# A change to a kernel

A Trainium2 kernel in raw Bass. Each change is traced through the code before it is run; then its result is given, and at the end why.

## The inputs

From the reference program:

~~~python
D_MODEL = 2048
BATCH = 1
SEQ = 256
DEPTH = 1
CHUNK = 64
EPS = 1e-6
N_MOD = 9
D_FF = 5632
SSD_D_INNER = 2048
SSD_HEAD_DIM = 64
SSD_HEADS = SSD_D_INNER // SSD_HEAD_DIM
SSD_GROUPS = 8
SSD_STATE = 128
SSD_CONV = 4
SSD_XBC = SSD_D_INNER + 2 * SSD_GROUPS * SSD_STATE
ATT_HEADS = 16
ATT_KV_HEADS = 4
ATT_HEAD_DIM = 128
ATT_WIDTH = ATT_HEADS * ATT_HEAD_DIM
ATT_KV_WIDTH = ATT_KV_HEADS * ATT_HEAD_DIM
IDX_HEADS = 16
IDX_HEAD_DIM = 64
TOPK_MAX = 256
Q_BLOCK = 128
ALIBI_MAX_BIAS = 8.0
N_BRANCH = 2
IN_SPLITS = (SSD_D_INNER, SSD_XBC, SSD_HEADS, ATT_WIDTH, ATT_KV_WIDTH, ATT_KV_WIDTH,
             IDX_HEADS * IDX_HEAD_DIM, IDX_HEAD_DIM, IDX_HEADS, N_BRANCH * D_MODEL)
D_IN_PROJ = sum(IN_SPLITS)
kernel_name = 'hybrid_ssd_dsa_macaron_block'
~~~

The reference program's inputs, by name, type and shape:

~~~text
x: float32 [1, 256, 2048]
c: float32 [1, 2048]
positions: int32 [1, 256]
w_ada: float32 [1, 2048, 18432]
b_ada: float32 [1, 18432]
norm_ffn1: float32 [1, 2048]
ffn1_w1: float32 [1, 2048, 5632]
ffn1_w3: float32 [1, 2048, 5632]
ffn1_w2: float32 [1, 5632, 2048]
norm_mix: float32 [1, 2048]
w_in: float32 [1, 2048, 14448]
ssd_conv_w: float32 [1, 4, 4096]
ssd_conv_b: float32 [1, 4096]
ssd_dt_bias: float32 [1, 32]
ssd_a_log: float32 [1, 32]
ssd_d: float32 [1, 32]
ssd_norm: float32 [1, 2048]
q_norm: float32 [1, 128]
k_norm: float32 [1, 128]
w_br_ssd: float32 [1, 2048, 2048]
w_br_att: float32 [1, 2048, 2048]
w_out: float32 [1, 2048, 2048]
norm_ffn2: float32 [1, 2048]
ffn2_w1: float32 [1, 2048, 5632]
ffn2_w3: float32 [1, 2048, 5632]
ffn2_w2: float32 [1, 5632, 2048]
~~~

## The kernel

This version passes the check below. Parts that the changes do not touch are left out, as marked.

~~~python
from contextlib import ExitStack
import numpy as np
import concourse.bass as bass
from concourse import mybir
F32 = mybir.dt.float32
F32R = mybir.dt.float32r
I32 = mybir.dt.int32
ALU = mybir.AluOpType
ACT = mybir.ActivationFunctionType
AX = mybir.AxisListType
P = 128
T = 256
HALF = T // P
D = 2048
KT = D // P
FF = 5632
NB = 512
FBLK = FF // NB
QB = D // NB
UNIT = 2 * NB
UPB = KT // 2
RAW = 4
SPLIT = 4
# ... lines 24 to 29 left out
ADA_COLS = 1024
# ... lines 31 to 35 left out
ADA_FIRST = 4
ADA_SHARE = (1, 4, 7)
N_SHARE = len(ADA_SHARE)
ADA_PEELED = (0, 2)
ADA_TRIP = 2
# ... lines 41 to 49 left out
ADA_MERGE = ADA_MIX + ADA_MIXED
# ... lines 51 to 87 left out
def build(nc, x, c, positions, w_ada, b_ada, norm_ffn1, ffn1_w1, ffn1_w3, ffn1_w2, norm_mix, w_in,
# ... lines 89 to 95 left out
    def region(size):
        at = base[0]
# ... lines 98 to 101 left out
    w_hi = place("w_hi", region(SPLIT * UNIT * 4), [SPLIT, UNIT], F32R)
    w_lo = place("w_lo", region(SPLIT * UNIT * 4), [SPLIT, UNIT], F32R)
# ... lines 104 to 110 left out
    vecT = place("vecT", region(114 * 4), [114])
# ... lines 112 to 170 left out
    c_row = place("c_row", at_temp + 39 * KB + 64, [P])
# ... lines 172 to 225 left out
    gates = (gate_ffn, gate_mix, gate_ffn)
# ... lines 227 to 237 left out
    h_dram = nc.dram_tensor("h_spill", (P, HALF, D), F32).ap()
    psum = ctx.enter_context(nc.psum_tensor("psum", [P, 8, NB], F32))
    def sem(name):
        return ctx.enter_context(nc.semaphore(name))
    raw_in = [sem(f"raw_in{k}") for k in range(RAW)]
    hi_ready = sem("hi_ready")
    split_ready = sem("split_ready")
    unit_done = sem("unit_done")
# ... lines 246 to 252 left out
    fold_step = sem("fold_step")
    fold_summed = sem("fold_summed")
    ada_summed = sem("ada_summed")
# ... lines 256 to 263 stand in the diff
    cols_ready = sem("cols_ready")
    cact_ready = sem("cact_ready")
    squares = sem("squares")
# ... lines 267 to 295 left out
    gate_turned = sem("gate_turned")
    gate_copied = sem("gate_copied")
    gate_out = sem("gate_out")
# ... lines 299 to 304 stand in the diff
    pair_read = [sem("pair_read0"), sem("pair_read1")]
    pos_in = sem("pos_in")
# ... lines 307 to 313 stand in the diff
    xs_blocked = sem("xs_blocked")
    xs_stored = sem("xs_stored")
    xs_moved = sem("xs_moved")
# ... lines 317 to 353 left out
    dist_ready = sem("dist_ready")
    sq_ready = sem("sq_ready")
    head_sums = sem("head_sums")
# ... lines 357 to 365 stand in the diff
    logits_ready = sem("logits_ready")
    exp_done = sem("exp_done")
    inv_ready = sem("inv_ready")
# ... lines 369 to 387 left out
    MIX = FFN_UNITS
    FRONT = MIX + 2 * UPB
    FRONT_COLS = SSD_H + G0 - KI0
    FRONT_KT = KT // 2
    FRONT_UNITS = range(FRONT, FRONT + 2)
# ... lines 393 to 420 left out
    SET_START = (0, 16, 32, 48, 64)
# ... lines 422 to 444 left out
    ADDED = [(0, at_unit["w3", 1, 5], 4), (1, at_unit["w1", 2, 5], 4), (0, at_unit["w3", 1, 7], 4),
# ... lines 446 to 479 left out
    def early_source(n):
# ... lines 481 to 484 left out
        return rows_cols(w1 if w == "w1" else w3, 2 * P * u, slice(block * NB, (block + 1) * NB))
# ... lines 486 to 489 left out
    BLOCK = 3 * UPB
    SECOND = 2 * UPB
    PEELED = (len(EARLY), FIRST + SECOND + BLOCK)
# ... lines 493 to 498 stand in the diff
        return w[row:row + 2 * P, cols].rearrange("(k p) n -> p k n", p=P)
    def blocked(o):
        f, i = divmod(o.n0, FBLK)
# ... lines 502 to 507 left out
        before = sum(1 for i in range(o.n0) if not blocked(At(i)))
        return At(before) if blocked(o) else o + (before - o.n0)
    def span(start, size):
        return slice(start, start + size) if isinstance(start, int) else bass.ds(start, size)
    def ffn_sources(f, first, i):
        w1, w3, w2 = ffn_w[f]
        if first:
            cols = (slice(0, NB), slice(0, NB), slice(NB, 2 * NB))
            return [rows_cols((w1, w3, w1)[w], 2 * P * j, cols[w]) for w, j in FIRST_ORDER]
        w2_rows = w2[span(i * NB, NB), :]
        cols = span((i + 1) * NB, NB)
# ... lines 519 to 526 left out
        cols = slice((FBLK - 1) * NB, FBLK * NB)
# ... lines 528 to 543 left out
    def ada_slot(m):
        first, merge, ffn2 = ADA_FIRST * KT, ADA_MERGE * KT, ADA_FFN2 * KT
# ... lines 546 to 553 left out
        before = landed + ((ffn2 - merge) // 2 if slot >= 2 else 0)
# ... lines 555 to 572 left out
    def ada_unit_after(where, w):
        if where in (0, 1):
            at = [ada_at(where, i) for i in range(ADA_PEELED[where] * KT)]
        elif where == "trip":
            at = [i * 5 // 4 for i in range(ADA_TRIP * KT)]
        elif where == "merge":
            at = [1 + 2 * i for i in range(KT)]
        else:
            at = [1 + i * 7 // 4 for i in range(KT)]
        return at.index(w) if w in at else None
# ... lines 583 to 592 left out
    BATCHES = ((ADA_FIRST, ADA_MIX), (ADA_MIX, ADA_FFN2), (ADA_FFN2, N_ADA))
# ... lines 594 to 606 left out
    def by_bands(half, src=aT_raw):
# ... lines 608 to 610 left out
    def _(sp):
        def load_unit(n, source):
            s = n.slot(RAW)
            if n.n0 >= RAW:
                sp.wait_ge(split_ready, n.count(plus=1 - RAW))
            sp.dma_start(as2(raw[:, s, :]), source).then_inc(raw_in[s], 16)
        def load_ada(m, source):
            slot, _, free = ada_slot(m)
            if free is not None:
                sp.wait_ge(ada_used, free)
            sp.dma_start(ada_row(slot), source).then_inc(ada_in[slot], 16)
        sp.dma_start(h[:], x[0].rearrange("(s p) d -> p s d", p=P)).then_inc(x_in, 16)
        for u in range(LATE[0]):
            if u < RAW:
                sp.wait_ge(ada_used, ada_own(FIRST_UNITS_AFTER[u]))
            load_unit(At(u), early_source(u))
        for f in range(2):
# ... lines 628 to 632 left out
            for u, source in enumerate(peeled):
# ... lines 634 to 636 left out
                if i is not None:
                    e, k = divmod(i, KT)
                    e += (ADA_FIRST, ADA_FFN2)[f]
                    if f and i == 0:
                        sp.wait_ge(unit_done, n)
# ... lines 642 to 659 left out
            for n in range(MIX, M0):
                for g in range(GROUPS):
                    if n == ssd_start[g] - 2:
                        if g == 0:
                            sp.wait_ge(cum_stored, 16)
                        if g >= 2:
                            sp.wait_ge(seg_ready, g - 1)
                        sp.dma_start(cum_spread[:, g % 2], cum_dram[4 * g:4 * g + 4, :].rearrange("(o r) n -> o r n", o=1)
                                     .broadcast_to((P, 4, T))).then_inc(cum_in[g % 2], 16)
                if n in FRONT_UNITS:
# ... lines 670 to 672 left out
                    sp.wait_ge(split_ready, n + 1 - RAW)
# ... lines 674 to 684 left out
            sp.wait_ge(o_done, HEADS)
            with sp.Fori(0, QB - 2) as trip:
                for u, source in enumerate(merge_sources(1, trip)):
# ... lines 688 to 691 left out
            gate_cols = [slice(base + (QB - 1) * NB, base + QB * NB) for base in (G0, G0 + D)]
            last = slice((QB - 1) * NB, QB * NB)
            quarter = {b: ffn_w2_sources(w_out[0][b * NB:(b + 1) * NB, :]) for b in (QB - 2, QB - 1)}
            closing = (block_sources(w_in[0], gate_cols[0]) + block_sources(w_in[0], gate_cols[1])
                       + block_sources(w_br_ssd[0], last) + block_sources(w_br_att[0], last)
                       + [quarter[b][2 * q + k] for b, q in MIX_CLOSING for k in range(2)])
            for u, source in enumerate(closing):
# ... lines 699 to 702 left out
        for q in range(QB):
            cols = slice(q * NB, (q + 1) * NB)
            to = out[0].rearrange("(s p) d -> p s d", p=P)[:, :, cols]
            if q < QB - 1:
# ... lines 707 to 716 stand in the diff
        nc.gpsimd.memset(upper[:], 1.0).then_inc(consts, 1)
        nc.gpsimd.memset(ones[:], 1.0).then_inc(consts, 1)
        nc.gpsimd.memset(mhalf[:], -0.5).then_inc(consts, 1)
# ... lines 720 to 731 left out
        def inverse_root(dst, mid, src, size, signal):
            nc.gpsimd.tensor_scalar(mid, src, 1.0 / size, EPS, ALU.mult, ALU.add).then_inc(mean_ready, 1)
# ... lines 734 to 745 left out
        def load_first(m):
# ... lines 747 to 759 left out
            for r, source in enumerate(sources):
                size = ADA_COLS // len(sources)
                dst = ada_row(slot)[:, r * size:(r + 1) * size].rearrange("p (c n) -> p c n", c=2)
                pool.dma_start(dst, source).then_inc(first_in[slot], 16)
        def move_merged(b):
# ... lines 765 to 767 left out
            for to in range(BANDS):
                pool.dma_start(mT_raw[32 * to:32 * (to + 1)],
                               act_dram[:, to, :].rearrange("(b c) n -> c b n", b=BANDS)).then_inc(merged_moved, 16)
        def bands_to(dst, src, moved):
            for to in range(BANDS):
                pool.dma_start(dst[32 * to:32 * (to + 1)], src[:, to, :].rearrange("(b c) n -> c b n", b=BANDS)).then_inc(moved, 16)
        def move_act(o):
# ... lines 775 to 778 left out
            for to in range(BANDS):
                pool.dma_start(aT_raw[32 * to:32 * (to + 1)],
                               act_dram[:, to, :].rearrange("(b c) n -> c b n", b=BANDS)).then_inc(act_moved, 16)
# ... lines 782 to 795 left out
        for n in range(MIX, M1):
# ... lines 797 to 813 left out
            for i, b in enumerate([at_block["k"]] + [at_block["q"] + j for j in range(4)]):
# ... lines 815 to 826 left out
    @block.scalar
    def _(act):
        done = [0]
# ... lines 830 to 836 stand in the diff
                         (ssd_conv_b, 32), (q_norm, 1), (k_norm, 1)):
            rows(vecs[row:row + count, :], v[0].rearrange("(r n) -> r n", n=P))
            row += count
# ... lines 840 to 846 left out
        def cast(n):
            act.wait_ge(raw_in[n.slot(RAW)], n.count(each=RAW, plus=1) * 16)
            if n.n0 >= SPLIT:
                act.wait_ge(unit_done, n.count(plus=1 - SPLIT))
            size = UNIT
            if n.per == 0 and n.n0 in FRONT_UNITS:
                act.wait_ge(front_in[n.n0 - FRONT], 16)
                size = FRONT_KT * FRONT_COLS
            nc.scalar.activation(w_hi[:, n.slot(SPLIT), 0:size], raw[:, n.slot(RAW), 0:size], ACT.Copy).then_inc(hi_ready, 1)
# ... lines 856 to 867 left out
        def square(f, q):
            cols = slice(q * NB, (q + 1) * NB)
            for half in range(HALF):
                if f and q == QB - 1:
                    act.wait_ge(half_ready, f) if half == 0 else act.wait_ge(h_ready, f * QB)
# ... lines 873 to 926 left out
        def keep(i):
            act.wait_ge(unit_done, KEPT_TO[i] + 1)
# ... lines 929 to 933 left out
        def silu(o, bank=0):
            act.wait_ge(prod_ready, o.count()) if o.n0 else None
            nc.scalar.activation(silu_a[:], psum[:, bank:bank + HALF, :], ACT.Silu).then_inc(silu_ready, 1)
        def moved_hi(o, n):
            act.wait_ge(act_moved, moves(o).count(plus=1) * 16 * BANDS)
            act.wait_ge(unit_done, n.count())
# ... lines 940 to 942 left out
        def act_hi(o, bank=4, dst=aT_hi):
# ... lines 944 to 946 left out
        def early():
            for n in range(SPLIT, len(EARLY)):
# ... lines 949 to 957 left out
                if n - 3 == at_unit["w1", 0, 7]:
                    act.wait_ge(unit_done, n - 2)
# ... lines 960 to 963 left out
                if n - 3 == at_unit["w1", 1, 7]:
                    act.wait_ge(unit_done, n - 2)
# ... lines 966 to 969 left out
        def ffn(f):
# ... lines 971 to 974 left out
            else:
                cast_units(n0 + W1_DONE + LAG)
                act.wait_ge(unit_done, n0 + W1_DONE)
                silu(At(o0))
            def second(n, o):
                for u in range(SECOND):
                    cast_units(n.n0 + u + 1)
                    if u == 4:
                        act.wait_ge(unit_done, n.n0)
# ... lines 984 to 986 left out
            def hidden(n, o):
                for u in range(BLOCK):
# ... lines 989 to 996 left out
                    if u == UPB - 1 + LAG:
                        act.wait_ge(unit_done, (n + UPB).count())
# ... lines 999 to 1008 left out
            for u in range(2 * UPB):
# ... lines 1010 to 1014 left out
                if u == UPB - 1 + LAG:
                    act.wait_ge(unit_done, n + UPB)
# ... lines 1017 to 1026 left out
        def close_tail(f, n):
            cast_units(n + 12)
            for q in range(QB):
                if q < QB - 1:
                    act.wait_ge(h_ready, (f - 1) * QB + q + 1)
                square(f, q)
                if f == 1 and q == QB - 1:
                    act.dma_start(h_dram, h[:]).then_inc(h_spilled, 16)
# ... lines 1035 to 1048 left out
        def conv_in(b):
            act.wait_ge(unit_done, end[b])
# ... lines 1051 to 1077 left out
        def conv_silu(b):
# ... lines 1079 to 1081 left out
            first = 0 if kind[b] == "xs" else 4 * i
            nc.scalar.activation(dst[:, first:first + 4, :], conv[:], ACT.Silu).then_inc(conv_out, 1)
# ... lines 1084 to 1095 left out
        def z_out(b):
            i = WBLOCKS[b][1]
            act.wait_ge(unit_done, end[b])
# ... lines 1099 to 1101 left out
        def front_copy():
            act.wait_ge(unit_done, FRONT_END)
# ... lines 1104 to 1116 left out
        def qi_out(b):
            i = WBLOCKS[b][1]
            act.wait_ge(unit_done, end[b])
# ... lines 1120 to 1122 left out
            ins.then_inc(pair_read[b % 2], 1)
        def v_out(b):
            act.wait_ge(unit_done, end[b])
# ... lines 1126 to 1132 stand in the diff
                act.wait_ge(head_sums, i)
            for half in range(HALF):
                ins = nc.scalar.activation(sq[:, half, :], psum[:, pair(b) + half, :], ACT.Square)
            ins.then_inc(sq_ready, 1)
        def k_out():
            act.wait_ge(head_turned, 1)
            act.wait_ge(h_spilled, 16)
            for j in range(2):
                ins = nc.scalar.activation(kT_hi[:, 2 * j:2 * j + 2, :], psum[:, 5 + j, :].rearrange("p (k t) -> p k t", k=2),
                                           ACT.Copy, scale=vecT[:, 113:114])
            ins.then_inc(head_ready, 1)
        def q_out(i, j):
            act.wait_ge(head_turned, 1 + 2 * i + j + 1)
            act.wait_ge(q_scale_ready, 1)
            nc.scalar.activation(qT_hi[:, 2 * j:2 * j + 2, :], psum[:, 7, :].rearrange("p (k t) -> p k t", k=2),
                                 ACT.Copy, scale=q_scale[:, 0:1]).then_inc(head_ready, 1)
# ... lines 1149 to 1193 left out
        def gate_out(n, b, which):
            act.wait_ge(unit_done, n.count())
# ... lines 1196 to 1211 left out
        def mixer():
# ... lines 1213 to 1286 left out
                    gate_out(At(M2 + UPB), b, 0)
                if u == 18:
                    gate_out(At(M2 + 2 * UPB), b, 1)
# ... lines 1290 to 1296 stand in the diff
        norm_first()
        ffn(0)
        norm(1)
# ... lines 1300 to 1303 left out
    def _(dve):
        done = [0]
        def sub(n):
            dve.wait_ge(hi_ready, n.count(plus=1))
            size = FRONT_KT * FRONT_COLS if n.per == 0 and n.n0 in FRONT_UNITS else UNIT
            nc.vector.tensor_tensor(w_lo[:, n.slot(SPLIT), 0:size], raw[:, n.slot(RAW), 0:size],
                                    w_hi[:, n.slot(SPLIT), 0:size], ALU.subtract).then_inc(split_ready, 1)
        def sub_units(upto):
            while done[0] < upto:
                sub(At(done[0]))
                done[0] += 1
        def ada_add(m, k):
# ... lines 1316 to 1323 left out
            else:
                dve.wait_ge(ada_used, m.count())
                nc.vector.scalar_tensor_tensor(out=acc[:], in0=src, scalar=cact[:, k:k + 1], in1=acc[:],
                                               op0=ALU.mult, op1=ALU.add).then_inc(ada_used, 1)
        def ada_acc_of(e):
            return ada_acc[e.n0 % 2 if ADA_FIRST <= e.n0 < ADA_MIX or e.n0 >= ADA_FFN2 else 0]
        def fold(e, which=range(ADA_COLS // FOLD_COLS)):
# ... lines 1331 to 1333 left out
            at = e + -BATCHES[i][0]
            where = fold_s[:, at.n0, :] if e.per == 0 else fold_s[:, bass.ds(at.trip * at.per + at.n0, 1), :]
            dve.wait_ge(ada_used, At((e.n0 + 1) * KT, e.per * KT, e.trip).count())
            for c in which:
# ... lines 1338 to 1342 left out
                nc.vector.tensor_reduce(dst, fold_tmp[:].rearrange("p (b r) -> p b r", r=FOLD), AX.X, ALU.add).then_inc(fold_step, 1)
        def mods_out(i, bank):
            e, last = BATCHES[i]
            cols = slice(8 * e, 8 * last)
            dve.wait_ge(fold_summed, i + 1)
            nc.vector.tensor_tensor(modT[:, cols], psum[:, bank, 0:8 * (last - e)], badaT[:, cols],
                                    ALU.add).then_inc(mod_ready, last - e)
        def mod_first(e):
# ... lines 1351 to 1354 left out
            nc.vector.tensor_tensor(both(modT), psum[:, 4 + e % 2, 0:2 * count].rearrange("p (c k) -> p c k", c=2),
                                    both(badaT), ALU.add).then_inc(mod_ready, 1)
            dve.wait_ge(mod_ready, e + 1)
            part = slice(tile, tile + count)
# ... lines 1359 to 1374 stand in the diff
            dve.wait_ge(pos_ready, 1)
            nc.vector.tensor_scalar(pos_row[:], pos_row[:], 6, None, ALU.arith_shift_right)
            nc.vector.tensor_scalar(pos_col[:], pos_col[:], 6, None, ALU.arith_shift_right).then_inc(pos_ready, 1)
# ... lines 1378 to 1380 left out
        def sum_squares(f):
            dve.wait_ge(squares, QB * (f + 1))
            nc.vector.tensor_reduce(row_sums[:], ssum[:], AX.X, ALU.add).then_inc(sums_ready, 1)
        dve.wait_ge(cact_ready, 1)
        def ada_first(m):
# ... lines 1386 to 1395 left out
            size = ADA_COLS // each
# ... lines 1397 to 1430 left out
        def lo(f, j):
# ... lines 1432 to 1462 left out
        def plain_shift():
            dve.wait_ge(shift_hi, 1)
            nc.vector.tensor_tensor(xu_lo[:, :, SHIFT], twice(modT[:, mod_cols(3)]), xu_hi[:, :, SHIFT],
                                    ALU.subtract).then_inc(shift_lo, 1)
        def plain_lo(j):
            dve.wait_ge(uhi_ready, j + 1)
            nc.vector.tensor_tensor(xu_lo[:, 2 * j:2 * j + 2, 0:T], xT_raw[:, 2 * j:2 * j + 2, :],
                                    xu_hi[:, 2 * j:2 * j + 2, 0:T], ALU.subtract).then_inc(ulo_ready, 1)
# ... lines 1471 to 1473 left out
        def plain_scale():
            dve.wait_ge(unit_done, end[0])
# ... lines 1476 to 1490 left out
        def norm(f):
            first = (0, MIX, ffn_base[1])[f]
# ... lines 1493 to 1495 left out
            nc.vector.tensor_scalar(rbase[:], row_sums[:], 1.0 / D, EPS, ALU.mult, ALU.add).then_inc(row_mean, 1)
# ... lines 1497 to 1517 left out
        def prod(o, n, bank=2):
            dve.wait_ge(unit_done, n.count())
# ... lines 1520 to 1534 left out
        def act_lo(o, bank=4, hi=aT_hi, lo=aT_lo):
            dve.wait_ge(ahi_ready, o.count(plus=1))
            nc.vector.tensor_tensor(lo[:], psum[:, bank:bank + 2, :].rearrange("p b (k t) -> p (b k) t", k=2),
                                    hi[:], ALU.subtract).then_inc(alo_ready, 1)
        def y_add(o, q, n, banks=(6, 4, 6, 4)):
            bank = banks[q]
            dve.wait_ge(unit_done, n.count())
# ... lines 1542 to 1546 left out
            nc.vector.tensor_tensor(y[:, :, cols], psum[:, bank:bank + HALF, :], y[:, :, cols], ALU.add).then_inc(y_added, 1)
        def add_kept(count):
            i, last, bank = ADDED[count]
            dve.wait_ge(unit_done, last + 1)
# ... lines 1551 to 1553 left out
            nc.vector.tensor_tensor(kept(i), psum[:, bank:bank + HALF, :], kept(i), ALU.add).then_inc(part_added, 1)
# ... lines 1555 to 1577 left out
        def ffn(f):
# ... lines 1579 to 1662 left out
            sub_units(n + 2)
            prod(At(o + 1), At(n))
            sub_units(n + 4)
# ... lines 1666 to 1669 left out
            sub_units(n + 10)
            close_all(2 * f, n, adds, 0.5)
        def close_all(k, n, adds, factor):
            gates_done[0] = k * (QB + 1)
            for q in range(2):
# ... lines 1675 to 1680 stand in the diff
            if k == 0:
                plain_shift()
                for j in range(3):
                    plain_lo(j)
                sub_units(MIX + 2)
                plain_lo(3)
                sub_units(MIX + 3)
            close_quarter(k, n, adds, factor)
            if k == 0:
                plain_lo(4)
                sub_units(MIX + 4)
                plain_lo(5)
        gates_done = [0]
        def gate_of(k, q):
            return gates[k][:, q:q + 1, :].broadcast_to((P, HALF, NB))
        def gate_step(k, q, factor):
            cols = slice(q * NB, (q + 1) * NB)
            nc.vector.scalar_tensor_tensor(out=y[:, :, cols], in0=gate_of(k, q), scalar=factor, in1=y[:, :, cols],
                                           op0=ALU.mult, op1=ALU.mult).then_inc(gated, 1)
            gates_done[0] += 1
            dve.wait_ge(gated, gates_done[0])
            return nc.vector.tensor_tensor(h[:, :, cols], h[:, :, cols], y[:, :, cols], ALU.add)
        def gate_quarter(k, n, adds, q, factor):
            y_add(At(adds + q), q, At(n + (6, 8, 12)[q]), CLOSING_BANK)
# ... lines 1705 to 1717 stand in the diff
            bank = CLOSING_BANK[q]
            dve.wait_ge(unit_done, n + 2 * UPB)
            dve.wait_ge(gated, gates_done[0])
            for half in range(HALF):
                ins = nc.vector.scalar_tensor_tensor(out=y[:, half, cols], in0=gates[k][:, q, :], scalar=factor,
                                                     in1=psum[:, bank + half, :], op0=ALU.mult, op1=ALU.mult)
                ins.then_inc(last_gated, 1) if half == 0 else ins.then_inc(y_added, 1)
            dve.wait_ge(last_gated, k + 1)
            nc.vector.tensor_tensor(h[:, 0, cols], h[:, 0, cols], y[:, 0, cols], ALU.add).then_inc(half_ready, 1)
            dve.wait_ge(y_added, adds + q + 1)
            nc.vector.tensor_tensor(h[:, 1, cols], h[:, 1, cols], y[:, 1, cols], ALU.add).then_inc(h_ready, 1)
        def pair(b):
            return 2 * (b % 2)
        def conv_tap(b, j):
# ... lines 1732 to 1735 left out
            for k in range(4):
# ... lines 1737 to 1739 left out
                nc.vector.scalar_tensor_tensor(out=conv[:, k, :], in0=padded[:, b % 2, k, j:j + T],
                                               scalar=convT[:, col:col + 1], in1=conv[:, k, :],
                                               op0=ALU.mult, op1=ALU.add).then_inc(taps, 1)
        def xs_bands(b):
            i = WBLOCKS[b][1]
            dve.wait_ge(conv_out, b + 1)
            dve.wait_ge(h_spilled, 16)
# ... lines 1747 to 1784 left out
        def cum_out():
# ... lines 1786 to 1789 left out
            nc.vector.tensor_tensor(acum[:, 2, :], psum[:, 4, 64:96], acum[:, 0, :], ALU.add).then_inc(acum_ready, 1)
# ... lines 1791 to 1822 left out
        def ssd_gate(g):
# ... lines 1824 to 1834 left out
            nc.vector.tensor_tensor(yg2[:], psum[:, 7, :].rearrange("p (s n) -> p s n", s=2), yg[:], ALU.add).then_inc(y_step, 1)
            dve.wait_ge(y_step, 4 * g + 3)
            nc.vector.tensor_tensor(yg2[:, 1, :], yg2[:, 1, :], y_far[:].rearrange("p k d -> p (k d)"), ALU.add).then_inc(y_step, 1)
# ... lines 1838 to 1849 left out
        def y_lo_out(g):
            dve.wait_ge(y_hi, g + 1)
            for k in range(2):
                for half in range(HALF):
                    ins = nc.vector.scalar_tensor_tensor(out=y_tokens(yT_lo, 2 * g + k)[:, half], in0=y_bands(k)[:, half],
                                                         scalar=vecT[:, 64 + 2 * g + k:65 + 2 * g + k],
                                                         in1=y_tokens(yT_hi, 2 * g + k)[:, half],
                                                         op0=ALU.mult, op1=ALU.subtract)
            ins.then_inc(y_lo, 1)
        def head_sum(i):
            dve.wait_ge(sq_ready, i + 1)
            nc.vector.tensor_reduce(h_sum[:], sq[:].rearrange("p s (k d) -> p (s k) d", d=HD), AX.X, ALU.add).then_inc(head_sums, 1)
        def head_norm(i, b):
# ... lines 1863 to 1865 left out
            for half in range(HALF):
                r = h_rstd[:, 4 * half:4 * half + 4].rearrange("p (k o) -> p k o", o=1).broadcast_to((P, 4, HD))
                ins = nc.vector.tensor_tensor(qn[:, half, :].rearrange("p (k d) -> p k d", k=4),
# ... lines 1869 to 1888 stand in the diff
                                    ALU.subtract).then_inc(p_lo_ready, 1)
        def index_add(j):
            dve.wait_ge(rel_ready, j + 1)
            for e in range(2):
                for half in range(HALF):
# ... lines 1894 to 1897 left out
                    else:
                        dve.wait_ge(score_step, i - 1)
                        ins = nc.vector.scalar_tensor_tensor(out=score[:, half, :], in0=rel[:, e, half, :],
                                                             scalar=wi[:, half, head:head + 1], in1=score[:, half, :],
                                                             op0=ALU.mult, op1=ALU.add)
# ... lines 1903 to 1930 left out
        def top_out():
# ... lines 1932 to 1935 left out
            nc.vector.tensor_tensor(dist[:], dist[:], score[:], ALU.add).then_inc(dist_ready, 1)
        def logits_out(a):
# ... lines 1938 to 1943 left out
            nc.vector.scalar_tensor_tensor(out=probs[:, a % 2], in0=dist[:], scalar=-slope,
                                           in1=psum[:, 5, :].rearrange("p (s t) -> p s t", s=2),
                                           op0=ALU.mult, op1=ALU.add).then_inc(logit_step, 1)
# ... lines 1947 to 1955 left out
        def o_lo_out(a):
            dve.wait_ge(o_hi, a + 1)
            nc.vector.tensor_tensor(oT_lo[:, a, :], psum[:, 4, 0:T], oT_hi[:, a, :], ALU.subtract).then_inc(o_lo, 1)
        def merge_ssd(n, b):
            dve.wait_ge(unit_done, n.count())
# ... lines 1961 to 1964 left out
        def merge_att(n, b):
            dve.wait_ge(unit_done, n.count())
# ... lines 1967 to 1972 left out
            nc.vector.tensor_tensor(sg0[:], sg0[:], sg1[:], ALU.add).then_inc(merged, 1)
# ... lines 1974 to 1990 left out
        def mixer():
            for n in range(MIX, M1):
# ... lines 1993 to 2032 left out
                if n == s + 2:
                    admit()
                if n - s in ROUNDS_AT:
# ... lines 2036 to 2042 stand in the diff
                        logits_out(a)
                    if n == att_slot[a] + 4:
                        probs_norm(a)
# ... lines 2046 to 2105 left out
    def _(pe):
        def turn(dst, src, rows_=P):
            return nc.tensor.transpose(dst, src, ident[0:rows_, 0:rows_])
        def unit(n, hi, lo, kt, bank, first, last):
            pe.wait_ge(split_ready, n.count(plus=1))
            s = n.slot(SPLIT)
            for half in range(HALF):
                toks = slice(half * P, (half + 1) * P)
                for k in range(2):
                    whi, wlo = w_hi[:, s, k * NB:(k + 1) * NB], w_lo[:, s, k * NB:(k + 1) * NB]
                    o = psum[:, bank + half, :]
                    a, b = first and k == 0, last and k == 1
                    nc.tensor.matmul(o, hi[:, kt + k, toks], whi, start=a, stop=False)
# ... lines 2119 to 2124 stand in the diff
            pe.wait_ge(fold_w_ready, P // FOLD + 1)
            pe.wait_ge(fold_step, 1 + 2 * (ADA_COLS // FOLD_COLS) * (last - ADA_FIRST))
            for g in range(P // FOLD):
# ... lines 2128 to 2131 left out
        def turn_act(o, bank=4):
            pe.wait_ge(prod_ready, o.count(plus=1))
            for k in range(4):
                for half in range(HALF):
                    ins = turn(psum[:, bank + k // 2, (k % 2) * T + half * P:(k % 2) * T + (half + 1) * P],
# ... lines 2137 to 2141 left out
        def share(m):
            e = set_of(m)
            i = m - SET_START[e]
            first = m == min(a for a in ADA_SHARE if set_of(a) == e)
            if first:
# ... lines 2147 to 2150 left out
            for j in range(8):
                ins = nc.tensor.matmul(psum[:, 4 + e % 2, j:j + 1], ada_row(slot)[:, j * P:(j + 1) * P], cact[:, i:i + 1],
                                       start=first and j == 0, stop=False, skip_group_check=True)
            ins.then_inc(ada_taken, 1)
        def warm_up(count):
            pe.wait_ge(x_in, 16)
            for _ in range(count):
# ... lines 2158 to 2164 stand in the diff
        turn(psum[:, 0, 128:256], convs[:])
        turn(psum[:, 0, 256:384], badas[:, 0, :])
        turn(psum[:, 0, 384:400], badas[0:16, 1, :], 16).then_inc(rows_turned, 1)
        def turn_x(f, j, src):
            bank = turn_bank(f, j)
            for k in range(2):
                for half in range(HALF):
                    ins = turn(psum[:, bank, k * T + half * P:k * T + (half + 1) * P],
                               src[:, half, (2 * j + k) * P:(2 * j + k + 1) * P])
            ins.then_inc(xn_turned, 1)
        def sum_first(e):
            last = SET_START[e + 1]
            count = SET_TILES[e][1]
            pe.wait_ge(ada_used, last if e == SETS - 1 else ada_own(last))
# ... lines 2179 to 2181 left out
            for j in range(8):
                at = j % (2 * count)
                ins = nc.tensor.matmul(psum[:, 4 + e % 2, at:at + 1], ada_acc[e % 2][:, j * P:(j + 1) * P], ones[:, 0:1],
# ... lines 2185 to 2199 left out
        def turn_h(f, j):
            pe.wait_ge(h_ready, (f - 1) * QB + j // 2 + 1)
# ... lines 2202 to 2222 left out
        def early():
            pe.wait_ge(staged, UPB)
            for n, (w, block, u) in enumerate(EARLY):
# ... lines 2226 to 2237 left out
                first, last = early_ends(n)
# ... lines 2239 to 2280 left out
        def ffn(f):
# ... lines 2282 to 2348 left out
            for i, (block, q) in enumerate(CLOSING):
                last = block == FBLK - 1
                hi, lo = (aT2_hi, aT2_lo) if last else (aT_hi, aT_lo)
# ... lines 2352 to 2360 left out
                if q >= 2 and not last:
                    pe.wait_ge(y_added, adds + q - 1)
                for k in range(2):
                    if f == 0 and 10 <= 2 * i + k < 14:
# ... lines 2365 to 2370 stand in the diff
                        turn_gate((2, 8)[f], GATE_BANK[2 * f])
        def fm_unit(n, kt, bank, first, last):
            pe.wait_ge(split_ready, n + 1)
            s = n % SPLIT
            for j in range(4):
                o = psum[:, bank + j // 2, (j % 2) * T:(j % 2 + 1) * T]
                for k in range(2):
                    cols = slice(k * NB + j * P, k * NB + (j + 1) * P)
                    a, b = first and k == 0 and j % 2 == 0, last and k == 1
                    nc.tensor.matmul(o, w_hi[:, s, cols], xT_hi[:, kt + k, :], start=a, stop=False, skip_group_check=True)
                    nc.tensor.matmul(o, w_hi[:, s, cols], xT_lo[:, kt + k, :], start=False, stop=False, skip_group_check=True)
                    ins = nc.tensor.matmul(o, w_lo[:, s, cols], xT_hi[:, kt + k, :], start=False, stop=b, skip_group_check=True)
            ins.then_inc(unit_done, 1)
        def plain_unit(n, kt, first, last):
            pe.wait_ge(split_ready, n + 1)
            s = n % SPLIT
            wide = slice(0, T + 2)
# ... lines 2388 to 2395 left out
            ins.then_inc(unit_done, 1)
        def front_unit(n):
            pe.wait_ge(split_ready, n + 1)
# ... lines 2399 to 2406 left out
            ins.then_inc(unit_done, 1)
        def turn_gate(chunk, bank):
            turn(psum[0:KT, bank, 0:P], modT[:, mod_cols(chunk)]).then_inc(gate_turned, 1)
        def plain(o, a, b, first=True, last=True):
# ... lines 2411 to 2436 left out
        def index(j):
# ... lines 2438 to 2444 left out
            for half in range(HALF):
                for e in range(2):
                    rows = slice(64 * e, 64 * e + 64)
                    ins = plain(psum[:, 5 + e, half * T:(half + 1) * T], qiT[rows, j, half * P:(half + 1) * P], kiT[rows, :])
            ins.then_inc(index_done, 1)
        def turn_heads(heads, bank):
            for i, k in enumerate(heads):
                for half in range(HALF):
                    ins = turn(psum[:, bank, i * T + half * P:i * T + (half + 1) * P], qn[:, half, k * HD:(k + 1) * HD])
# ... lines 2454 to 2456 left out
            pe.wait_ge(rel_ready, 8)
            turn_heads((0, 1), 5)
            turn_heads((2, 3), 6).then_inc(head_turned, 1)
# ... lines 2460 to 2476 stand in the diff
                plain(o, qT_hi[:, m, toks], kT_hi[:, g, :], True, False)
                plain(o, qT_hi[:, m, toks], kT_lo[:, g, :], False, False)
                ins = plain(o, qT_lo[:, m, toks], kT_hi[:, g, :], False, True)
            ins.then_inc(logits_done, 1)
        def turn_probs(a):
# ... lines 2482 to 2484 left out
            for k in range(2):
                for half in range(HALF):
                    ins = turn(psum[:, 6, k * T + half * P:k * T + (half + 1) * P], probs[:, a % 2, half, k * P:(k + 1) * P])
# ... lines 2488 to 2517 left out
        def mixer():
# ... lines 2519 to 2592 left out
            for i, (b, q) in enumerate(MIX_CLOSING):
                last = b == QB - 1
                hi, lo = (mT2_hi, mT2_lo) if last else (mT_hi, mT_lo)
# ... lines 2596 to 2613 left out
        def merge_unit(n, part, u, reads):
# ... lines 2615 to 2620 left out
            hi, lo = ((xT_hi, xT_lo), (xT_hi, xT_lo), (yT_hi, yT_lo), (oT_hi, oT_lo))[part]
# ... lines 2622 to 2659 left out
~~~

## The check

Each version is built for the chip and then run in the instruction-level simulator with its race detector on. The run must end, and the outputs must be finite and agree with the reference within bounds. A version can fail by a data race, a semaphore race, a deadlock, NaN or inf, wrong values, a read of memory that it has not written, or a refusal by the build. The simulator fills memory that was never written with NaN and refuses most reads of bytes that still belong to an earlier tile. The race detector takes semaphore waits and drains, with what follows from them, as order. Queue order serves between TensorE's matmuls and transposes, except in the row-tile case below; on another engine it does not order a compute instruction's write after an earlier compute instruction's read, whatever the distance. It also counts as data races, when nothing orders them, two engines on one PSUM bank and 32-partition quadrant, reads included; two matmuls from different row tiles of one tiling mode into one bank and quadrant; and two Pool instructions in which different Q7 cores both read or both write the same 16 partitions, the cores being counted from each operand's start partition. A wait on an engine's compute instruction covers its earlier compute instructions. Most reads of SBUF or PSUM bytes last written under another tensor's name are refused, padding included.

## Change 1, to the kernel above

~~~diff
--- before.py
+++ after.py
@@ -256,8 +256,6 @@
     mod_ready = sem("mod_ready")
     rows_in = sem("rows_in")
     c_in = sem("c_in")
-    c_turned = sem("c_turned")
-    c_ready = sem("c_ready")
     x_in = sem("x_in")
     consts = sem("consts")
     rows_turned = sem("rows_turned")
@@ -299,6 +297,7 @@
     gate_ready = sem("gate_ready")
     gated = sem("gated")
     last_gated = sem("last_gated")
+    piece_done = sem("piece_done")
     half_ready = sem("half_ready")
     h_ready = sem("h_ready")
     stored = sem("stored")
@@ -307,7 +306,6 @@
     pos_ready = sem("pos_ready")
     q_scale_ready = sem("q_scale_ready")
     h_spilled = sem("h_spilled")
-    h_loaded = sem("h_loaded")
     pads = sem("pads")
     taps = sem("taps")
     conv_out = sem("conv_out")
@@ -357,9 +355,7 @@
     head_rstd = sem("head_rstd")
     head_turned = sem("head_turned")
     head_ready = sem("head_ready")
-    k_lo_ready = sem("k_lo_ready")
-    q_lo_ready = sem("q_lo_ready")
-    v_hi_ready = sem("v_hi_ready")
+    head_lo = sem("head_lo")
     p_lo_ready = sem("p_lo_ready")
     logits_done = sem("logits_done")
     logit_step = sem("logit_step")
@@ -493,6 +489,7 @@
     BODY = 2 * BLOCK
     CLOSING = [(9, 0), (9, 1), (10, 0), (10, 1), (9, 2), (10, 2), (9, 3), (10, 3)]
     CLOSING_BANK = (6, 4, 6, 4)
+    PIECES_OUT = ((0, 0, NB, 4), (1, 0, NB // 2, 5), (1, NB // 2, NB // 2, 0))
     MIX_CLOSING = [(o - FBLK + QB, q) for o, q in CLOSING]
     mod_cols = lambda chunk: slice(chunk * KT, (chunk + 1) * KT)
     def rows_cols(w, row, cols):
@@ -707,10 +704,10 @@
                 sp.wait_ge(h_ready, 2 * QB + q + 1)
                 sp.dma_start(to, h[:, :, cols]).then_inc(stored, 16)
                 continue
-            for half in range(HALF):
-                sp.wait_ge(half_ready, 3) if half == 0 else sp.wait_ge(h_ready, 3 * QB)
-                sp.dma_start(to[:, half, :], h[:, half, cols]).then_inc(stored, 16)
-        sp.wait_ge(stored, 16 * (QB + 1))
+            for i, (half, at, size, bank) in enumerate(PIECES_OUT):
+                sp.wait_ge(half_ready, 3 + i)
+                sp.dma_start(to[:, half, at:at + size], h[:, half, q * NB + at:q * NB + at + size]).then_inc(stored, 16)
+        sp.wait_ge(stored, 16 * (QB + 2))
     @block.gpsimd
     def _(pool):
         nc.gpsimd.memset(ident[:], 0.0).then_inc(consts, 1)
@@ -830,7 +827,7 @@
         def rows(dst, src):
             act.dma_start(dst, src).then_inc(rows_in, 16)
         act.dma_start(c_row[0:KT, :], c[0].rearrange("(r n) -> r n", n=P)).then_inc(c_in, 16)
-        act.wait_ge(c_ready, 1)
+        act.wait_ge(cols_ready, 1)
         nc.scalar.activation(cact[:], vecT[:, 0:KT], ACT.Silu).then_inc(cact_ready, 1)
         row = 0
         for v, count in ((c, 16), (norm_ffn1, 16), (norm_mix, 16), (norm_ffn2, 16), (ssd_norm, 16),
@@ -1126,7 +1123,7 @@
             act.wait_ge(h_spilled, 16)
             for half in range(HALF):
                 ins = nc.scalar.activation(vt_hi[:, half, :], psum[:, pair(b) + half, :], ACT.Copy)
-            ins.then_inc(v_hi_ready, 1)
+            ins.then_inc(head_ready, 1)
         def head_squares(i, b):
             act.wait_ge(unit_done, end[b])
             if i:
@@ -1290,7 +1287,7 @@
             n = M2 + 4 * UPB
             cast_units(n + 5)
             merged_hi(mT2_hi, 0)
-            act.dma_start(h[:], h_dram).then_inc(h_loaded, 16)
+            act.dma_start(h[:], h_dram).then_inc(h_spilled, 16)
             cast_units(n + 6)
             gate_copy(1)
             close_tail(2, n)
@@ -1359,16 +1356,16 @@
             nc.vector.scalar_tensor_tensor(out=scale_col[:, part], in0=modT[:, mod_cols(1)][:, part], scalar=1.0,
                                            in1=vecT[:, KT:2 * KT][:, part], op0=ALU.add, op1=ALU.mult).then_inc(scale_ready, 1)
         nc.vector.memset(fold_tmp[:], 0.0).then_inc(fold_step, 1)
-        dve.wait_ge(c_turned, 1)
-        nc.vector.tensor_copy(vecT[:, 0:KT], psum[:, 1, 0:KT]).then_inc(c_ready, 1)
+        dve.wait_ge(rows_turned, 1)
+        nc.vector.tensor_copy(vecT[:, 0:KT], psum[:, 1, 0:KT]).then_inc(cols_ready, 1)
         def columns():
-            dve.wait_ge(rows_turned, 1)
+            dve.wait_ge(rows_turned, 2)
             nc.vector.tensor_copy(vecT[:, KT:114], psum[:, 0, KT:114])
             nc.vector.tensor_copy(convT[:], psum[:, 0, 128:256])
             nc.vector.tensor_copy(badaT[:], psum[:, 0, 256:400]).then_inc(cols_ready, 1)
         def position_rows():
             dve.wait_ge(pos_in, 16 * 5)
-            dve.wait_ge(cols_ready, 1)
+            dve.wait_ge(cols_ready, 2)
             nc.vector.tensor_scalar(q_scale[:], vecT[:, 112:113], float(HD ** -0.5), None, ALU.mult).then_inc(q_scale_ready, 1)
             nc.vector.tensor_copy(key_pos[:], pos_row[:])
             nc.vector.tensor_copy(query_pos[:], pos_col[:]).then_inc(pos_ready, 1)
@@ -1675,6 +1672,11 @@
                 gate_quarter(k, n, adds, q, factor)
                 sub_units(n + 12 + q)
             gate_last(k, adds, factor)
+            if k == 2:
+                sub_units(n + 16)
+                gate_quarter(k, n, adds, 2, factor)
+                last_pieces(n, factor)
+                return
             sub_units(n + 15)
             gate_quarter(k, n, adds, 2, factor)
             sub_units(n + 16)
@@ -1705,13 +1707,24 @@
             if q == 0:
                 dve.wait_ge(gate_ready, 16 * (k + 1))
                 if k == 1:
-                    dve.wait_ge(h_loaded, 16)
+                    dve.wait_ge(h_spilled, 32)
             dve.wait_ge(y_added, adds + q + 1)
             gate_step(k, q, factor).then_inc(h_ready, 1)
         def gate_last(k, adds, factor):
             dve.wait_ge(y_added, adds)
             gate_step(k, QB - 1, factor).then_inc(gated, 1)
             gates_done[0] += 1
+        def last_pieces(n, factor):
+            q = QB - 1
+            dve.wait_ge(gated, gates_done[0])
+            for i, (half, at, size, bank) in enumerate(PIECES_OUT):
+                cols = slice(q * NB + at, q * NB + at + size)
+                dve.wait_ge(piece_done, i + 1)
+                nc.vector.scalar_tensor_tensor(out=y[:, half, cols], in0=gates[2][:, q, at:at + size], scalar=factor,
+                                               in1=psum[:, bank, 0:size], op0=ALU.mult,
+                                               op1=ALU.mult).then_inc(last_gated, 1)
+                dve.wait_ge(last_gated, 3 + i)
+                nc.vector.tensor_tensor(h[:, half, cols], h[:, half, cols], y[:, half, cols], ALU.add).then_inc(half_ready, 1)
         def close_quarter(k, n, adds, factor):
             q = QB - 1
             cols = slice(q * NB, (q + 1) * NB)
@@ -1869,20 +1882,20 @@
                                               psum[:, pair(b) + half, :].rearrange("p (k d) -> p k d", k=4), r, ALU.mult)
             ins.then_inc(pair_read[b % 2], 1)
         def v_lo(b):
-            dve.wait_ge(v_hi_ready, 1)
+            dve.wait_ge(head_ready, 1)
             nc.vector.tensor_tensor(vt_lo[:], psum[:, pair(b):pair(b) + HALF, :], vt_hi[:], ALU.subtract).then_inc(pair_read[b % 2], 1)
         def k_lo():
-            dve.wait_ge(head_ready, 1)
+            dve.wait_ge(head_ready, 2)
             dve.wait_ge(dist_ready, 1)
             nc.vector.scalar_tensor_tensor(out=kT_lo[:], in0=psum[:, 5:7, :].rearrange("p b (k t) -> p (b k) t", k=2),
                                            scalar=vecT[:, 113:114], in1=kT_hi[:], op0=ALU.mult,
-                                           op1=ALU.subtract).then_inc(k_lo_ready, 1)
+                                           op1=ALU.subtract).then_inc(head_lo, 1)
         def q_lo(i, j):
-            dve.wait_ge(head_ready, 1 + 2 * i + j + 1)
+            dve.wait_ge(head_ready, 2 + 2 * i + j + 1)
             dve.wait_ge(q_scale_ready, 1)
             nc.vector.scalar_tensor_tensor(out=qT_lo[:, 2 * j:2 * j + 2, :], in0=psum[:, 7, :].rearrange("p (k t) -> p k t", k=2),
                                            scalar=q_scale[:, 0:1], in1=qT_hi[:, 2 * j:2 * j + 2, :], op0=ALU.mult,
-                                           op1=ALU.subtract).then_inc(q_lo_ready, 1)
+                                           op1=ALU.subtract).then_inc(head_lo, 1)
         def probs_lo(a):
             dve.wait_ge(pT_ready, a + 1)
             nc.vector.tensor_tensor(pT_lo[:, a % 2], psum[:, 6, :].rearrange("p (k t) -> p k t", k=2), pT_hi[:, a % 2],
@@ -2036,7 +2049,6 @@
                     top_round()
                 if n == s + 14:
                     top_out()
-                if n == s + 15:
                     k_lo()
                 for a in range(HEADS):
                     if n == att_slot[a] + 2:
@@ -2119,6 +2131,23 @@
                     nc.tensor.matmul(o, hi[:, kt + k, toks], wlo, start=False, stop=False)
                     ins = nc.tensor.matmul(o, lo[:, kt + k, toks], whi, start=False, stop=b)
             ins.then_inc(unit_done, 1)
+        def last_quarter_unit(n, hi, lo, kt, first, last):
+            pe.wait_ge(split_ready, n + 1)
+            s = n % SPLIT
+            for half, at, size, bank in PIECES_OUT:
+                toks = slice(half * P, (half + 1) * P)
+                o = psum[:, bank, 0:size]
+                for k in range(2):
+                    whi = w_hi[:, s, k * NB + at:k * NB + at + size]
+                    wlo = w_lo[:, s, k * NB + at:k * NB + at + size]
+                    a, b = first and k == 0, last and k == 1
+                    nc.tensor.matmul(o, hi[:, kt + k, toks], whi, start=a, stop=False)
+                    nc.tensor.matmul(o, hi[:, kt + k, toks], wlo, start=False, stop=False)
+                    ins = nc.tensor.matmul(o, lo[:, kt + k, toks], whi, start=False, stop=b)
+                if last:
+                    ins.then_inc(piece_done, 1)
+            if not last:
+                ins.then_inc(unit_done, 1)
         def sum_folds(i, bank):
             e, last = BATCHES[i]
             n = last - e
@@ -2158,7 +2187,7 @@
                 nc.tensor.matmul(psum[:, 5, :], ident[:], h[:, 0, 0:NB], start=True, stop=True)
         pe.wait_ge(consts, 6)
         pe.wait_ge(c_in, 16)
-        turn(psum[:, 1, 0:KT], c_row[0:KT, :], KT).then_inc(c_turned, 1)
+        turn(psum[:, 1, 0:KT], c_row[0:KT, :], KT).then_inc(rows_turned, 1)
         share(ADA_SHARE[0])
         pe.wait_ge(rows_in, 16 * 11)
         turn(psum[:, 0, 0:114], vecs[0:114, :], 114)
@@ -2365,6 +2394,9 @@
                         if 2 * i + k == 10:
                             pe.wait_ge(gate_copied, 1)
                         turn_h(1, 2 * i + k - 10)
+                    if f == 1 and q == QB - 1:
+                        last_quarter_unit(n + 2 * i + k, hi, lo, 2 * k, k == 0 and not last, k == 1 and last)
+                        continue
                     unit(At(n + 2 * i + k), hi, lo, 2 * k, CLOSING_BANK[q], k == 0 and not last, k == 1 and last)
                     if i == 1 and k == 0:
                         pe.wait_ge(mod_ready, (ADA_MIX, N_ADA)[f])
@@ -2460,17 +2492,15 @@
         def turn_q(b, i, j):
             pe.wait_ge(pair_read[b % 2], b // 2 + 1)
             pe.wait_ge(y_gated, GROUPS)
-            pe.wait_ge(head_ready, 1)
+            pe.wait_ge(head_ready, 2)
             if i or j:
-                pe.wait_ge(q_lo_ready, 2 * i + j)
+                pe.wait_ge(head_lo, 1 + 2 * i + j)
             turn_heads((2 * j, 2 * j + 1), 7).then_inc(head_turned, 1)
         def logits(a):
             g, m = divmod(a, 4)
-            pe.wait_ge(q_lo_ready, 2 * g + m // 2 + 1)
+            pe.wait_ge(head_lo, 1 + 2 * g + m // 2 + 1)
             if a:
                 pe.wait_ge(logits_ready, a)
-            else:
-                pe.wait_ge(k_lo_ready, 1)
             for half in range(HALF):
                 toks = slice(half * P, (half + 1) * P)
                 o = psum[:, 5, half * T:(half + 1) * T]
~~~

### Trace

1. Hunks in order.
 - Semaphores: `c_turned`, `c_ready`, `h_loaded`, `k_lo_ready`, `q_lo_ready`, `v_hi_ready` go; `piece_done`, `head_lo` come.
 - `PIECES_OUT`: (half 0, 512 columns, bank 4), (half 1, columns 0-255, bank 5), (half 1, columns 256-511, bank 0).
 - SP: three stores of the last quarter on `half_ready` 3, 4, 5; the final wait is `16 * (QB + 2)`.
 - ACT: `cols_ready` 1 before the SiLU; `v_out` raises `head_ready`; the reload of `h` raises `h_spilled`.
 - DVE start: `rows_turned` 1 and 2, `cols_ready` 1 and 2.
 - `close_all`: for k == 2, a branch into `last_pieces`; `h_spilled` 32 for k == 1.
 - `v_lo`, `k_lo`, `q_lo`: renumbered; `k_lo()` moves from n == s + 15 to s + 14.
 - PE: `last_quarter_unit`, the `rows_turned` increment, the branch in closing, and renumbered waits in `turn_q` and `logits`.

2. Start-up. Is `rows_turned` ambiguous? PE turns `c_row` into bank 1 with +1, later `badas[0:16]` with +1. Both increments come from PE, and matmuls complete in program order, as the Trainium skill states in the page on TensorE. So 1 means the c turn and 2 means all rows. `columns()` now waits for 2. `cols_ready` is likewise DVE twice: the copy of `vecT[:, 0:KT]`, then the `badaT` copy. ACT needs only columns 0:KT, and waits 1. `position_rows` needs column 112 and waits 2. `vecT[:, KT:114]` is disjoint from what the SiLU reads. The printed waits agree.

3. `h_spilled`. Can the reload help satisfy a wait for 16? The spill gives 16. ACT itself waits `h_spilled, 16` in `v_out` and `k_out`, well before it issues the reload in the mixer's end, so the spill is full before the reload can add anything. `xs_bands` on DVE waits 16 early in the mixer; the reload sits after `merged_hi(mT2_hi, 0)`, whose data depends on DVE's later merging. `gate_quarter` for k = 1 waits 32, which is both transfers complete. The two transfers are never in flight together, so the shared-semaphore hazard of the DMA page does not arise.

4. `head_ready`. The count is now v = 1, k = 2, then q_out(i, j) = 3 + 2i + j. `q_lo` waits `2 + 2 * i + j + 1`: for (0,0) 3, for (3,1) 10. `turn_q` waits 2, meaning k_out done. All increments are on ACT. This needs `v_out` issued before `k_out`; the lines of ACT's mixer that set that order are left out. What is printed: `k_out` waits `head_turned` 1, and PE's k turn waits `rel_ready` 8, so k_out comes late, after all indexing. Nothing printed contradicts v first.

5. `head_lo`. k_lo = 1, q_lo(i, j) = 2 + 2i + j. `turn_q` for (0,1) waits 1 + 1 = 2, which is q_lo(0,0), the last reader of bank 7. `logits(0)` waits 2, covering k_lo and q_lo(0,0); `logits(15)`: g = 3, m = 3, waits 1 + 6 + 1 + 1 = 9, which is k_lo plus eight q_lo. This also replaces the removed `k_lo_ready` wait. If q_lo(0,0) preceded k_lo on DVE, 2 would still need both.

6. The moved `k_lo`. Does it block DVE too early? It waits `dist_ready` 1, just raised by `top_out()` above it, and `head_ready` 2. The latter needs k_out, so PE's k turn after `rel_ready` 8. The top-k rounds work on scores that already need all indexing. A circle would require PE's turn or ACT's k_out to sit behind a wait that only `k_lo()` or DVE's later work can meet, such as the split of a unit that DVE has not yet split at s + 14. The slots of `turn_k` and `k_out` are left out; the printed lines show no such circle.

7. Closing order on PE for f = 1: i = 6 is (9, 3), units n+12 and n+13; i = 7 is (10, 3), units n+14 and n+15. `last` is true only for block 10. At n+12, k = 0, `first` is true, so each bank gets one start matmul at its inner k = 0. Three banks, three groups: no `first_mm` clears another group's bits. At n+15 `last` is true, and `piece_done` rises after each piece instead of `unit_done`.

8. Is `unit_done` short by one? Casting n+15 waits for n+12 units, and `gate_quarter` q = 2 waits n+12. `close_quarter`, which waited n+16, is not run for k = 2. No later weight unit exists, so no printed wait needs the missing one.

9. Bank 0. Who used it before PE's first write at n+12? The SiLU of the hidden blocks reads banks 0-1. Block 10's activations feed aT2, already the operand at i = 2, (10, 0); that operand depends on SiLU, product, turn and split. So those accesses precede in PE's queue through its operand waits. The gate turn at i = 1 writes `GATE_BANK[2]`, whose value is left out. Were it bank 0, would ACT's copy be unordered with n+12? PE at (9, 3) runs `pe.wait_ge(y_added, adds + q - 1)`, namely adds + 2. That is quarter 1's `y_add`, which DVE issues after quarter 0's `gate_ready, 16 * (k + 1)`, and `gate_ready` follows the copied gate's transfer. That line orders it either way. The same wait frees banks 4-5 from quarter 1's `y_add`.

10. Concurrency in unit n+15: DVE reads bank 4 after `piece_done` 1 while PE writes bank 5; then bank 5 while PE writes 0; then 0 after 3. PE never returns to a released bank, so no collision.

11. DVE order for k = 2: q0, q1, `gate_last`, `sub_units(n + 16)`, q2, pieces. Does splitting n+15 before q2's `y_add` lock? Its cast needs `unit_done` n+12, i.e. units through (10, 2), which need `y_added` of at most adds + 1 or so; q0's add is already done. No circle.

12. Counters. `gated` per k: q0, q1, two in `gate_last`, q2 = 5 = QB + 1, matching `gates_done`. `last_pieces` waits that total, so `gate_last`'s read of `y` and write of `h` are complete. `last_gated` was 2 after k = 0, 1; the waits are 3, 4, 5. `half_ready` was 2; SP waits 3, 4, 5. SP's `h_ready` needs stop at 2·QB + 3, which q2 supplies. `stored`: 3 + 3 transfers = 6·16 = 16·(QB + 2).

13. Operands: `gates[2][:, q, at:at+size]` and `psum[:, bank, 0:size]` are both [P, size], with one PSUM tensor input, legal for DVE. `y` and `h` slices are disjoint between pieces, and each store reads only its own finished piece.

14. Weighing: no fault followed from a printed line. The riskiest new access is the bank 0 write at unit n+12, closed by `pe.wait_ge(y_added, adds + q - 1)` with the operand waits for block 10. What remains is the unseen placement of `v_out`, `k_out` and `turn_k` around the moved `k_lo()`. The forecast is a pass.

Verdict before the run: it passes the check (chance of passing: 77 in 100).

### Result

The version passed the check. It also gave the right result on a Trainium2 chip.

## Why change 1 passed

A near version failed with a data race:

~~~text
PsumBankConflict: PSUM bank conflict (core 0): DVE READ(psum) and the earlier PE WRITE(psum) both use PSUM bank 5, partitions 0-31, and nothing orders them: the earlier instruction is PE instruction #11885 and engine DVE is only synchronized with PE instructions through #11879.
Prior Instruction I-22457 :  PE Matmult out=[dt.float32@psum_set+2816:[[4096, 128], [1, 256]]] in=[dt.float32r@w_hi_50_set+1792:[[4096, 128], [1, 256]], dt.float32r@aT2_lo_114_set+896:[[1024, 128], [1, 128]]] start_tensor_calc=False stop_tensor_calc=True tile_size=(128, 128) tile_position=(0, 0)  update:S[piece_done]++1
[cut]
~~~

From that version to this one (the hunks that bear on the fault; one other is left out):

~~~diff
--- before.py
+++ after.py
@@ -490,5 +490,5 @@
     CLOSING = [(9, 0), (9, 1), (10, 0), (10, 1), (9, 2), (10, 2), (9, 3), (10, 3)]
     CLOSING_BANK = (6, 4, 6, 4)
-    PIECES_OUT = ((0, 0, NB), (1, 0, NB // 2), (1, NB // 2, NB // 2))
+    PIECES_OUT = ((0, 0, NB, 4), (1, 0, NB // 2, 5), (1, NB // 2, NB // 2, 0))
     MIX_CLOSING = [(o - FBLK + QB, q) for o, q in CLOSING]
     mod_cols = lambda chunk: slice(chunk * KT, (chunk + 1) * KT)
@@ -1718,9 +1718,9 @@
             q = QB - 1
             dve.wait_ge(gated, gates_done[0])
-            for i, (half, at, size) in enumerate(PIECES_OUT):
+            for i, (half, at, size, bank) in enumerate(PIECES_OUT):
                 cols = slice(q * NB + at, q * NB + at + size)
                 dve.wait_ge(piece_done, i + 1)
                 nc.vector.scalar_tensor_tensor(out=y[:, half, cols], in0=gates[2][:, q, at:at + size], scalar=factor,
-                                               in1=psum[:, CLOSING_BANK[q] + half, at:at + size], op0=ALU.mult,
+                                               in1=psum[:, bank, 0:size], op0=ALU.mult,
                                                op1=ALU.mult).then_inc(last_gated, 1)
                 dve.wait_ge(last_gated, 3 + i)
@@ -2132,17 +2132,21 @@
                     ins = nc.tensor.matmul(o, lo[:, kt + k, toks], whi, start=False, stop=b)
             ins.then_inc(unit_done, 1)
-        def last_unit(n, hi, lo, bank):
+        def last_quarter_unit(n, hi, lo, kt, first, last):
             pe.wait_ge(split_ready, n + 1)
             s = n % SPLIT
-            for i, (half, at, size) in enumerate(PIECES_OUT):
+            for half, at, size, bank in PIECES_OUT:
                 toks = slice(half * P, (half + 1) * P)
-                o = psum[:, bank + half, at:at + size]
+                o = psum[:, bank, 0:size]
                 for k in range(2):
                     whi = w_hi[:, s, k * NB + at:k * NB + at + size]
                     wlo = w_lo[:, s, k * NB + at:k * NB + at + size]
-                    nc.tensor.matmul(o, hi[:, 2 + k, toks], whi, start=False, stop=False)
-                    nc.tensor.matmul(o, hi[:, 2 + k, toks], wlo, start=False, stop=False)
-                    ins = nc.tensor.matmul(o, lo[:, 2 + k, toks], whi, start=False, stop=k == 1 and i != 1)
-                ins.then_inc(piece_done, 1)
+                    a, b = first and k == 0, last and k == 1
+                    nc.tensor.matmul(o, hi[:, kt + k, toks], whi, start=a, stop=False)
+                    nc.tensor.matmul(o, hi[:, kt + k, toks], wlo, start=False, stop=False)
+                    ins = nc.tensor.matmul(o, lo[:, kt + k, toks], whi, start=False, stop=b)
+                if last:
+                    ins.then_inc(piece_done, 1)
+            if not last:
+                ins.then_inc(unit_done, 1)
         def sum_folds(i, bank):
             e, last = BATCHES[i]
@@ -2391,6 +2395,6 @@
                             pe.wait_ge(gate_copied, 1)
                         turn_h(1, 2 * i + k - 10)
-                    if f == 1 and 2 * i + k == 2 * UPB - 1:
-                        last_unit(n + 2 * i + k, hi, lo, CLOSING_BANK[q])
+                    if f == 1 and q == QB - 1:
+                        last_quarter_unit(n + 2 * i + k, hi, lo, 2 * k, k == 0 and not last, k == 1 and last)
                         continue
                     unit(At(n + 2 * i + k), hi, lo, 2 * k, CLOSING_BANK[q], k == 0 and not last, k == 1 and last)
~~~

The place most easily broken is the hand-over of the last quarter from PE to DVE in pieces. In `last_pieces` DVE waits `piece_done, i + 1` and reads one piece while PE goes on to the next. `PIECES_OUT = ((0, 0, NB, 4), (1, 0, NB // 2, 5), (1, NB // 2, NB // 2, 0))` gives each piece a bank of its own, so PE never returns to a bank that it has released.

The near version had two pieces of half 1 in one bank: `o = psum[:, bank + half, at:at + size]`, with `CLOSING_BANK[3]` = 4, put both in bank 5. Its message names bank 5 and PE #11885, a 256-column matmul at offset 2816 = 5·512 + 256, the third piece, with `update:S[piece_done]++1`. DVE was synchronized only through #11879. Six matmuls make a piece, so #11879 ends the second one, on which `piece_done` 2 sits. DVE's read of columns 0-255 of bank 5 thus met PE's write of columns 256-511. The DVE read is not named by id; it is likely the second piece's.

The deciding rule is the checker's, one bank and 32-partition quadrant for two engines; the Trainium skill's PSUM page states the same for disjoint columns.

The trace in hindsight. Steps 7 and 10 decided it: separate banks, one group in each. Step 9's "That line orders it either way" speaks of the gate's copy only, and holds for it if `gate_ready`, whose increment is left out, follows that copy; the operand chain covers block 10's SiLU. `GATE_BANK` and some other earlier uses of bank 0 are left out. Step 11's "at most adds + 1 or so" is right: casting n+15 needs the units through n+11, and at (9, 2) the code waits `adds + q - 1` with q = 2, so adds + 1; only (9, 3), from unit n+12, waits adds + 2, and quarter 1's add is also done by then. Steps 4 and 6 rested on left-out placement; the pass settles those orders in the simulator, and the chip's result was right.

To carry over. When a PSUM result is handed to another engine in pieces while TensorE still writes later pieces, check that no two pieces share a bank and quadrant; disjoint columns do not separate them.
